# A change to a kernel

A Trainium2 kernel in raw Bass. Each change is traced through the code before it is run; then its result is given, and at the end why.

## The inputs

From the reference program:

~~~python
D_MODEL = 1024
BATCH = 1
SEQ = 256
DEPTH = 1
DEC_BATCH = 8
DEC_SEQ = 8
PAST_LEN = 1024
PAGE_SIZE = 128
D_CONV = D_MODEL // 2
N_HEADS = 8
QK_NOPE_DIM = 64
QK_ROPE_DIM = 32
QK_DIM = QK_NOPE_DIM + QK_ROPE_DIM
V_DIM = 64
D_ATTN = N_HEADS * V_DIM
D_MIX = D_CONV + D_ATTN
Q_LORA_RANK = 3 * D_MODEL // 8
KV_LORA_RANK = D_MODEL // 4
D_IN = 2 * D_CONV + Q_LORA_RANK + KV_LORA_RANK + QK_ROPE_DIM
CONV_WIDTH = 31
N_EXPERTS = 32
TOP_K = 4
D_EXPERT = D_MODEL
SWIGLU_LIMIT = 7.0
SWIGLU_ALPHA = 1.702
ROPE_THETA = 10000.0
Q_BLOCK = 128
EXPERT_BLOCK = 128
NORM_EPS = 1e-6
ATTN_SCALE = QK_DIM ** -0.5
kernel_name = "hymba_conformer_mla_moe_step"
~~~

The reference program's inputs, by name, type and shape:

~~~text
x_prompt: float32 [1, 256, 1024]
x_sample: float32 [8, 8, 1024]
cache_kv_latent: float32 [1, 81, 128, 256]
cache_k_rope: float32 [1, 81, 128, 32]
state_conv: float32 [1, 8, 30, 512]
page_table: int32 [8, 8]
norm_mix: float32 [1, 1024]
w_in: float32 [1, 1024, 1696]
norm_q_lat: float32 [1, 384]
w_uq: float32 [1, 384, 8, 96]
norm_kv_lat: float32 [1, 256]
w_ukv: float32 [1, 256, 8, 128]
norm_qk_q: float32 [1, 80]
norm_qk_k: float32 [1, 80]
conv_w: float32 [1, 31, 512]
conv_b: float32 [1, 512]
conv_ln_g: float32 [1, 512]
conv_ln_b: float32 [1, 512]
norm_out_conv: float32 [1, 512]
norm_out_attn: float32 [1, 512]
w_out: float32 [1, 1024, 1024]
norm_ffn: float32 [1, 1024]
w_router: float32 [1, 1024, 32]
b_router: float32 [1, 32]
w_gate_up: float32 [1, 32, 1024, 2048]
b_gate_up: float32 [1, 32, 2048]
w_down: float32 [1, 32, 1024, 1024]
b_down: float32 [1, 32, 1024]
~~~

## The kernel

This version passes the check below. Parts that the changes do not touch are left out, as marked.

~~~python
import concourse.bass as bass
from concourse import mybir
from concourse.alu_op_type import AluOpType as ALU
from contextlib import ExitStack
F32 = mybir.dt.float32
I32 = mybir.dt.int32
U32 = mybir.dt.uint32
ACT = mybir.ActivationFunctionType
X_AXIS = mybir.AxisListType.X
D = 1024
KD = D // 128
SEQ, DEC_B, DEC_T = 256, 8, 8
NS = DEC_B * DEC_T
# ... lines 14 to 16 left out
NC = len(CHUNKS)
DC = 512
CC = DC // 128
W = 31
H, DN, DR, DV = 8, 64, 32, 64
# ... lines 22 to 24 left out
PAGE, PAGES = 128, 8
POOL_PAGES = 81
NE, TOPK = 32, 4
DE = 1024
LIMIT, ALPHA = 7.0, 1.702
EPS = 1e-6
SCALE = DQ ** -0.5
# ... lines 32 to 39 stand in the diff
SEG = W + DEC_T
SEG0 = W - 1 + SEQ
# ... lines 42 to 58 stand in the diff
                n *= d
            v = sb[0:rows, off:off + n]
            if len(dims) == 2:
                v = v.rearrange("p (a b) -> p a b", a=dims[0])
            if len(dims) == 3:
                v = v.rearrange("p (a b c) -> p a b c", a=dims[0], b=dims[1])
# ... lines 65 to 76 stand in the diff
            nonlocal o
            o += n
            return o - n
        ql = view(take(NC * QL), NC, QL)
        ckvT = view(take(2 * T), 2, T)
# ... lines 82 to 108 left out
        cos = view(take(NC * 16), NC, 16)
        sin = view(take(NC * 16), NC, 16)
# ... lines 111 to 128 left out
        conv_t = view(R_W + 8192 + 1024, NC, DC)
        attn_t = view(R_W + 8192 + 2560, NC, DC)
        assert 8192 + 2560 + 1536 <= 13568
        o = R_W
        xn2 = view(take(NC * D), NC, D)
        xg = view(take(KD * 128), KD, 128)
        ysb = view(take(2 * 512), 2, 512)
        sel = view(take(NC * 128), NC, 128)
        selg = view(take(NC * 192), NC, 192)
# ... lines 138 to 144 stand in the diff
        wk = view(take(2 * 512), 2, 512)
        wv = view(take(2 * 512), 2, 512)
        R_C = take(CC * GLU_W)
# ... lines 148 to 154 stand in the diff
        lgT = view(take(384), 384)[0:NE]
# ... lines 156 to 163 stand in the diff
        upper = cst[:, C_UP:C_UP + 128]
        ones = cst[:, C_ONE:C_ONE + 128]
        causal3 = cst[:, C_CAUS:C_CAUS + 384]
        iota = cst[:, C_IOTA:C_IOTA + 64]
        pidx = cst[:, C_PIDX:C_PIDX + 1]
        eps = cst[:, C_EPS:C_EPS + 1]
        one_row = cst[:, C_ONE0:C_ONE0 + 64]
        cw = own("cw", [128, 32 * CC])
        gc = own("gc", [128, 31])
# ... lines 173 to 187 left out
        krn = own("krn", [128, NS])
        pm = own("pm", [128, 2, 2])
        psm = own("psm", [128, 2, 2])
        rsm = own("rsm", [128, 2, 2])
        wr = own("wr", [128, KD, NE])
        br = own("br", [128, NE])
        v8 = own("v8", [128, NC, 8])
        i8 = own("i8", [128, NC, 8], U32)
# ... lines 196 to 203 stand in the diff
        sems = {}
        def S(name):
            if name not in sems:
                sems[name] = ctx.enter_context(nc.semaphore(name))
            return sems[name]
        def bc(ap, shape, axis):
            return ap.unsqueeze(axis).broadcast_to(shape)
# ... lines 211 to 217 left out
        def _(sp):
            sp.dma_start(X[:, 0:2, :], x_prompt[0].rearrange("(c p) d -> p c d", p=128)).then_inc(S("x_in"), 16)
            sp.dma_start(X[0:NS, 2, :], x_sample.rearrange("b t d -> (b t) d")).then_inc(S("x_in"), 16)
            sp.wait_ge(S("g_in"), 80)
            sp.wait_ge(S("st_in"), 32)
            for cols, arrived in ((slice(2 * DC, D_IN), "win_in"), (slice(0, 2 * DC), "winc_in")):
                for kk in range(2):
                    sp.dma_start(win[:, 4 * kk:4 * kk + 4, cols],
                                 w_in[0, 512 * kk:512 * kk + 512, cols].rearrange("(k p) n -> p k n", p=128)).then_inc(S(arrived), 16)
            w4 = w_ukv[0].rearrange("(l p) h d -> l p h d", p=128)
            for l in range(2):
                sp.dma_start(wk[:, l, :].rearrange("p (h d) -> p h d", h=H), w4[l][:, :, 0:DN]).then_inc(S("wkv_in"), 16)
                sp.dma_start(wv[:, l, :].rearrange("p (h d) -> p h d", h=H), w4[l][:, :, DN:128]).then_inc(S("wkv_in"), 16)
            sp.dma_start(wuq, w_uq[0].rearrange("(k p) h d -> p k (h d)", p=128)).then_inc(S("wuq_in"), 16)
            def load_pages(n, t, first):
                pages = [sp.value_load(pt_sb[0:1, bass.ds(n * PAGES + j, 1)], min_val=0, max_val=POOL_PAGES - 1)
                         for j in range(PAGES)]
                if not first:
                    sp.wait_ge(S("ck_used"), n - 1)
                for j, page in enumerate(pages):
                    arrived = S(f"ck_in{t}" if j < PAGES // 2 else f"ck2_in{t}")
                    sp.dma_start(ck[t][:, j, LAT:CROW],
                                 cache_kv[0, bass.ds(page, 1)].rearrange("a p c -> p (a c)")).then_inc(arrived, 16)
                    sp.dma_start(ck[t][:, j, 0:DR],
                                 cache_kr[0, bass.ds(page, 1)].rearrange("a p c -> p (a c)")).then_inc(arrived, 16)
            sp.wait_ge(S("pt_in"), 16)
            sp.wait_ge(S("proj_done"), 3 + 2 * CC)
# ... lines 245 to 260 stand in the diff
            sp.wait_ge(S("ck_used"), DEC_B)
            sp.dma_start(lng, conv_ln_g[0:1].partition_broadcast(128)).then_inc(S("ln_in"), 16)
# ... lines 263 to 301 stand in the diff
            sp.wait_ge(S("y_out"), 32)
# ... lines 303 to 308 stand in the diff
            for t in (m1, dg, pn, qrT):
                pool.memset(t[:], 0.0)
            pool.memset(ckv[:], 0.0)
            pool.drain()
            pool.memset(X[NS:128, 2, :], 0.0)
# ... lines 314 to 337 left out
            pool.dma_start(lat_s[0].rearrange("b t d -> (b t) d"), ckv[0:NS, 2, LAT:CROW]).then_inc(S("out"), 16)
            pool.dma_start(rope_s[0].rearrange("b t d -> (b t) d"), ckv[0:NS, 2, 0:DR]).then_inc(S("out"), 16)
# ... lines 340 to 346 left out
            def rope_squares(n, t, first):
# ... lines 348 to 351 left out
                pool.tensor_tensor(sqr[:], ck[t][:, :, 0:DR], ck[t][:, :, 0:DR], ALU.mult).then_inc(S("sqr"), 1)
# ... lines 353 to 356 left out
            def tap_products(c):
                pool.tensor_tensor(s_prod.rearrange("p (s q) j -> p s q j", s=DEC_B), windows(c),
                                   cw[:, 0:W * CC].rearrange("p (j c) -> p c j", c=CC)[:, bass.ds(c, 1), :].unsqueeze(1)
                                   .broadcast_to([128, DEC_B, DEC_T, W]), ALU.mult).then_inc(S("s_prod"), 1)
# ... lines 361 to 372 left out
            pool.memset(bdn, 0.0)
            pool.memset(lgT[:], 0.0)
            pool.memset(GT[:], 0.0)
            pool.drain()
            pool.memset(xn2[NS:128, 2, :], 0.0)
# ... lines 378 to 385 stand in the diff
        def _(pe):
            def mm(out, lhsT, rhs, a, b):
                return pe.matmul(out, lhsT, rhs, start=a, stop=b)
            def tr(out, in_, n=128):
                return pe.transpose(out, in_, ident[0:n, 0:n])
            pe.wait_ge(S("cst_in"), 16)
            pe.wait_ge(S("rows_in"), 16 * 7)
            tr(PS[7][:, 0:124], rows1[:], 124)
            tr(PS[7][:, 128:159], rows2[:], 31).then_inc(S("gains_T"), 1)
# ... lines 395 to 459 left out
            for c in ORDER:
                n = CHUNKS[c][1]
                for j in range(3):
                    dst = PS[3][:, 320 + NS * j:320 + NS * j + NS] if c == 2 else PS[4 + c][:, 128 * j:128 * j + n]
# ... lines 464 to 496 left out
            mm(PS[2][0:NS, :], krn[:], qrT[:], False, True).then_inc(S("s_new"), 1)
            kv_up(2)
            for i in range(4):
                c, src = ((0, kt), (0, qt), (1, kt), (1, qt))[i]
# ... lines 501 to 522 left out
            def part_max(n):
                pe.wait_ge(S("m_part"), n + 1)
                tr(PS[6][:, 0:128], m1[:]).then_inc(S("m_T"), 1)
            def part_spread(n):
                pe.wait_ge(S("m_diag"), n + 1)
                mm(PS[6][:, 128:256], ones, dg[:], True, True).then_inc(S("m_all"), 1)
            def part_out(n, t):
# ... lines 530 to 532 left out
                mm(PS[7][0:64, 0:260], pn[:], ckv[:, 2, ONE:CROW], False, True).then_inc(S("ck_used"), 1)
# ... lines 534 to 538 left out
            def sequence(n, t, first):
                pair = n - t
                def transposes(b):
# ... lines 542 to 548 left out
                    tr(PS[b % 2][:, 256:384], ck[t][:, b, 0:128]).then_inc(S("c_T"), 1)
# ... lines 550 to 553 left out
                for b in range(PAGES):
# ... lines 555 to 569 left out
                    mm(half, cT[:, b % 2, 256:384], qrT[:, cols], False, True).then_inc(S("scores"), 1)
# ... lines 571 to 588 left out
            def p_scores(h):
# ... lines 590 to 592 left out
                mm(PS[h % 2][:, 128:384], qT[0:DQ, h, 128:256], kT[0:DQ, h, :], True, True).then_inc(S("p_sc"), 1)
# ... lines 594 to 600 left out
            def p_out(h):
# ... lines 602 to 607 left out
                mm(PS[4 + h % 2][:, 128:256], pT[h % 2][:, 2, :], vt[:, 1, v], False, True).then_inc(S("p_out"), 1)
# ... lines 609 to 658 left out
            for c in range(NC):
                pe.wait_ge(S("mixT"), 4 + c)
                for hf in range(2):
                    merge(c, hf, range(4)).then_inc(S("merged"), 1)
# ... lines 663 to 674 left out
            for k in range(KD):
                last = mm(PS[2][0:NE, 0:T], wr[:, k, :], xT[:, k, :], k == 0, k == KD - 1)
            last.then_inc(S("route_mm"), 1)
            pe.wait_ge(S("lgT"), 1)
            for c in range(NC):
                last = tr(PS[3][:, 32 * c:32 * c + 32], lgT[:, 128 * c:128 * c + 128], 32)
# ... lines 681 to 713 stand in the diff
                    for c in range(NC):
# ... lines 715 to 741 stand in the diff
                for c in range(NC):
                    for hf in range(2):
                        q = 2 * c + hf
                        if q >= 3:
# ... lines 746 to 752 stand in the diff
                    last = tr(PS[4][:, 128 * c:128 * c + 128], hsb[:, 128 * c:128 * c + 128])
                last.then_inc(S("h_tr"), 1)
# ... lines 755 to 780 stand in the diff
                for c in range(NC):
                    tr(PS[4][:, 128 * c:128 * c + 128], selg[:, c, 0:128])
                    last = tr(PS[7][:, 128 * c:128 * c + 128], selg[:, c, 64:192])
# ... lines 784 to 790 stand in the diff
        def _(act):
            act.dma_start(cst[:], c_pack).then_inc(S("cst_in"), 16)
            act.dma_start(rows2[0:8, :], norm_mix[0].rearrange("(k p) -> k p", p=128)).then_inc(S("rows_in"), 16)
            act.dma_start(rows2[8:11, :], norm_q_lat[0].rearrange("(k p) -> k p", p=128)).then_inc(S("rows_in"), 16)
            act.dma_start(rows2[11:15, :], conv_b[0].rearrange("(k p) -> k p", p=128)).then_inc(S("rows_in"), 16)
# ... lines 796 to 799 left out
            act.dma_start(cos[:], c_cos).then_inc(S("rope_in"), 16)
            act.dma_start(sin[:], c_sin).then_inc(S("rope_in"), 16)
            act.dma_start(gkv[:], norm_kv_lat[0:1].partition_broadcast(128)).then_inc(S("g_in"), 16)
            for g, src in ((gqk, norm_qk_q), (gkk, norm_qk_k)):
                act.dma_start(g[:, 0:80], src[0:1].partition_broadcast(128)).then_inc(S("g_in"), 16)
                act.dma_start(g[:, 80:96], src[0:1, 64:80].partition_broadcast(128)).then_inc(S("g_in"), 16)
# ... lines 806 to 830 left out
            root(rs[:, 0:3], ss[:, 0:3], 1 / D).then_inc(S("root"), 1)
# ... lines 832 to 846 left out
            def q_copy(i):
# ... lines 848 to 851 left out
                for hb in range(2):
                    src = PS[4 + hb][0:n, 0:384].rearrange("p (h d) -> p h d", h=4)
                    copy(q[:, 4 * hb:4 * hb + 4, 0:DN], src[:, :, 0:DN]).then_inc(S("q_nope"), 1)
# ... lines 855 to 890 left out
            act.nop().then_inc(S("rows_ev"), 1)
# ... lines 892 to 894 left out
            def probs(n, t):
                act.wait_ge(S("s_sub"), n + 1)
                act.activation(s_all[t], s_all[t], ACT.Exp, scale=SCALE)
                act.activation(pn[0:NS, :], pn[0:NS, :], ACT.Exp, scale=SCALE).then_inc(S("probs"), 1)
# ... lines 899 to 927 left out
            def p_exp(h):
# ... lines 929 to 936 left out
                act.nop().then_inc(S("p_exp"), 1)
# ... lines 938 to 987 left out
            n_iter = act.value_load(tab[0:1, 0:1], min_val=NE // 2, max_val=MAX_ITER)
# ... lines 989 to 999 left out
        def _(dve):
            def tt(out, a, b, op):
                return dve.tensor_tensor(out, a, b, op)
            def ts(out, a, s1, s2=None, op0=ALU.mult, op1=ALU.mult):
                return dve.tensor_scalar(out, a, s1, s2, op0, op1) if s2 is not None else dve.tensor_scalar(out, a, s1, None, op0)
# ... lines 1005 to 1074 left out
            def q_rotate(i):
# ... lines 1076 to 1078 left out
                for hb in range(2):
# ... lines 1080 to 1083 left out
                    cs, sn = (z[0:n, c, :].unsqueeze(1).unsqueeze(1).broadcast_to([n, 4, 2, 16]) for z in (cos, sin))
# ... lines 1085 to 1133 left out
            for i, c in enumerate(ORDER):
                r, n = CHUNKS[c]
                dve.wait_ge(S("ql_T"), i + 1)
                src = PS[3][:, 320:512] if c == 2 else PS[4 + c][:, 0:384]
# ... lines 1138 to 1169 left out
            for b in range(8):
                c, hb, dst = b // 4, b % 2, (kT, qT)[b // 2 % 2]
# ... lines 1172 to 1174 left out
            def scale_half(n, t, half):
                dve.wait_ge(S("rk"), 2 * n + half + 1)
                dve.wait_ge(S("scores"), n * PAGES + 4 * half + 4)
                src = PS[4 + half][:, :].rearrange("p (b c) -> p b c", b=4)[:, :, 64 * t:64 * t + 64]
# ... lines 1179 to 1181 left out
            def maxima(n, t):
# ... lines 1183 to 1186 left out
                tt(m1[0:NS, 0:64], m1[0:NS, 0:64], snew[0:NS, bass.ds(n * 64, 64)], ALU.max).then_inc(S("m_part"), 1)
            def diagonal(n):
# ... lines 1189 to 1191 left out
                ts(dg[0:64, 0:64], ident[0:64, 0:64], mx[0:64, 0:1]).then_inc(S("m_diag"), 1)
            def subtract(n, t):
                dve.wait_ge(S("m_all"), n + 1)
                tt(s_all[t], s_all[t], bc(PS[6][:, 128:192], [128, PAGES, 64], 1), ALU.subtract)
                tt(pn[0:NS, :], snew[0:NS, bass.ds(n * 64, 64)], PS[6][0:NS, 128:192], ALU.subtract).then_inc(S("s_sub"), 1)
            def normalise(n):
# ... lines 1198 to 1200 left out
                ts(ocn[0:64], PS[7][0:64, 4:260], rden[0:64, 0:1]).then_inc(S("oc_n"), 1)
            def keep(n):
                dve.wait_ge(S("oc_T"), n + 1)
                dst = ocT.rearrange("p l (h x) -> p l h x", h=H)[:, :, :, bass.ds(n * DEC_T, DEC_T)]
                dve.tensor_copy(dst, PS[6][:, 256:512].rearrange("p (l x) -> p l x", l=2)[:, :, 0:64].rearrange("p l (h q) -> p l h q", h=H)).then_inc(S("ocT"), 1)
# ... lines 1206 to 1209 left out
            def sequence(n, t, first, chunk=None):
                for b in range(PAGES):
                    m = n * PAGES + b
                    dve.wait_ge(S("sq"), m + 1)
                    dve.tensor_reduce(s8[:, b, :], sqk[b % 2].rearrange("p (h d) -> p h d", h=H), X_AXIS, ALU.add).then_inc(S("kss"), 1)
                    if b % 4 == 3:
                        half = b // 4
                        if b == 3:
                            dve.wait_ge(S("sqr"), n + 1)
                            dve.tensor_reduce(rss[:], sqr[:], X_AXIS, ALU.add).then_inc(S("rss_done"), 1)
                        dve.drain()
                        h8 = s8[:, 4 * half:4 * half + 4, :]
                        tt(h8, h8, bc(rss[:, 4 * half:4 * half + 4], [128, 4, H], 2), ALU.add).then_inc(S("ss_half"), 1)
# ... lines 1223 to 1236 left out
                    if chunk is not None and b == 7:
                        dve.wait_ge(S("s_prod"), chunk + 1)
                        dve.tensor_reduce(acc[:, bass.ds(chunk, 1), SEQ:T].rearrange("p a b -> p (a b)"), s_prod,
                                          X_AXIS, ALU.add).then_inc(S("s_sum"), 1)
# ... lines 1241 to 1247 left out
            tt(acc[:, :, SEQ:T], acc[:, :, SEQ:T], bc(g_cb[:], [128, CC, NS], 2), ALU.add).then_inc(S("conv_done"), 1)
# ... lines 1249 to 1253 left out
            def p_scores(h):
# ... lines 1255 to 1257 left out
                tt(pr[h % 2], PS[h % 2][:, 0:384].rearrange("p (a b) -> p a b", a=3),
                   causal3.rearrange("p (a b) -> p a b", a=3), ALU.add).then_inc(S("p_s"), 1)
# ... lines 1260 to 1263 left out
                ts(pm[:, h % 2, :], pm[:, h % 2, :], -SCALE).then_inc(S("p_m"), 1)
            def p_rows(h):
# ... lines 1266 to 1272 left out
                dve.engine_nop().then_inc(S("p_o"), 1)
# ... lines 1274 to 1279 left out
            dve.tensor_copy(attn_t[0:NS, 2, :], PS[7][0:NS, :]).then_inc(S("attn_done"), 1)
# ... lines 1281 to 1288 left out
            for c, (r, n) in enumerate(CHUNKS):
                ts(attn_t[0:n, c, :], attn_t[0:n, c, :], rs[0:n, c:c + 1]).then_inc(S("attn_n"), 1)
            dve.wait_ge(S("root"), 3)
            for c in range(NC):
                ts(conv_t[:, c, :], PS[(6, 7, 3)[c]][:, :], mv[:, c, 0:1], rs[:, 3 + c:4 + c], ALU.subtract, ALU.mult).then_inc(S("ln"), 1)
# ... lines 1294 to 1297 left out
            tt(conv_t, conv_t, bc(lnb, [128, NC, DC], 1), ALU.add).then_inc(S("ln"), 1)
            def mix(i):
                kind, c = i // 3, i % 3
# ... lines 1301 to 1303 left out
                tt(xT[:, k:k + 4, r:r + n], PS[(0, 1, 2, 6, 7, 6)[i]][:, :].rearrange("p (a b) -> p a b", a=4)[:, :, 0:n],
                   bc((g_oa if kind == 0 else g_oc)[:], [128, 4, n], 2), ALU.mult).then_inc(S("mixT"), 1)
# ... lines 1306 to 1313 left out
            tt(conv_t, conv_t, ez, ALU.mult).then_inc(S("ln"), 1)
            dve.wait_ge(S("root"), 4)
            for c in range(NC):
                ts(conv_t[:, c, :], conv_t[:, c, :], rs[:, 6 + c:7 + c]).then_inc(S("conv_n"), 1)
            for i in range(3, 6):
                mix(i)
            for c, (r, n) in enumerate(CHUNKS):
                for hf in range(2):
                    dve.wait_ge(S("merged"), 2 * c + hf + 1)
                    xs = X[0:n, c, 512 * hf:512 * hf + 512]
                    last = tt(xs, xs, PS[(4, 0, 2)[c] + hf][0:n, :], ALU.add)
                dve.drain()
                dve.engine_nop().then_inc(S("h_rows"), 1)
            dve.wait_ge(S("root"), 5)
            for c, (r, n) in enumerate(CHUNKS):
                ts(xn2[0:n, c, :], X[0:n, c, :], rs[0:n, 9 + c:10 + c]).then_inc(S("xn2"), 1)
            for g in range(6):
# ... lines 1331 to 1333 left out
                tt(xT[:, k:k + 4, r:r + n], PS[(0, 1, 4, 5, 6, 7)[g]][:, :].rearrange("p (a b) -> p a b", a=4)[:, :, 0:n],
                   bc(g_ffn[:, k:k + 4], [128, 4, n], 2), ALU.mult).then_inc(S("hT"), 1)
            dve.wait_ge(S("route_mm"), 1)
            dve.wait_ge(S("moe_zero"), 1)
            dve.tensor_copy(lgT[:, 0:T], PS[2][0:NE, 0:T]).then_inc(S("lgT"), 1)
            dve.wait_ge(S("route_mm"), 2)
            tt(lg[:], PS[3][:, 0:NC * NE].rearrange("p (c e) -> p c e", c=NC), bc(br[:], [128, NC, NE], 1), ALU.add)
            dve.drain()
            for c in range(NC):
                dve.max(v8[:, c, :], lg[:, c, :])
            dve.drain()
            for c in range(NC):
                dve.max_index(i8[:, c, :], v8[:, c, :], lg[:, c, :])
# ... lines 1347 to 1423 stand in the diff
                    pos = posI[:, :, bass.ds(2 * i + t, 1)].broadcast_to([128, NC, SLOTS])
                    last = tt(sel[:, :, 64 * t:64 * t + 64], bc(iota, [128, NC, SLOTS], 1), pos, ALU.is_equal)
                dve.drain()
                dve.engine_nop().then_inc(S("sel"), 1)
            def select_gates(i):
                for c in range(NC):
                    pos = [posI[:, c, bass.ds(2 * i + t, 1)] for t in range(2)]
                    gat = [gateI[:, c, bass.ds(2 * i + t, 1)] for t in range(2)]
# ... lines 1432 to 1434 left out
                dve.engine_nop().then_inc(S("selg"), 1)
            def take_tokens(v):
                dve.wait_ge(S("gathered"), v)
                for j in range(2):
                    tt(xg[:, 4 * j:4 * j + 4, :], PS[5 + j][:, :].rearrange("p (a b) -> p a b", a=4),
                       bc(g_ffn[:, 4 * j:4 * j + 4], [128, 4, 128], 2), ALU.mult)
                dve.drain()
                dve.engine_nop().then_inc(S("xg"), 1)
            def swiglu(i, t):
                dve.wait_ge(S("gu_done"), 2 * i + t + 1)
                ts(gsb_, PS[0][:, :], LIMIT, None, ALU.min).then_inc(S("g_min"), 1)
                ts(usb_, PS[1][:, :], -LIMIT, LIMIT, ALU.max, ALU.min).then_inc(S("gu_ev"), 1)
                dve.drain()
                dve.scalar_tensor_tensor(usb_, usb_, 1.0, gsb_, ALU.add, ALU.mult)
                dve.drain()
                dve.wait_ge(S("sig"), 2 * i + t + 1)
                tt(hsb, usb_, sgb_, ALU.mult).then_inc(S("h"), 1)
            def add_rows(v):
                for q in range(6):
# ... lines 1454 to 1463 stand in the diff
                select(i + 1)
                swiglu(i, 0)
                add_rows(i)
                swiglu(i, 1)
                dve.wait_ge(S("sel_T"), i + 1)
                select_gates(i + 1)
                take_tokens(i + 2)
            add_rows(n_iter)
            dve.drain()
            dve.engine_nop().then_inc(S("y_done"), 1)
# ... lines 1474 to 1479 left out
def _constants():
# ... lines 1481 to 1483 left out
    pack = np.zeros((128, C_W), f)
# ... lines 1485 to 1489 left out
    pack[:, C_CAUS + 256:C_CAUS + 384] = later
    pack[:, C_IOTA:C_IOTA + 64] = np.arange(64)
    pack[:, C_PIDX] = i
    pack[:, C_EPS] = EPS
    pack[0, C_ONE0:C_ONE0 + 64] = 1
    pos = np.zeros(NC * 128, f)
    pos[:SEQ] = np.arange(SEQ)
    pos[SEQ:T] = np.tile(PAGE * PAGES + np.arange(DEC_T), DEC_B)
# ... lines 1498 to 1504 stand in the diff
    from concourse import mybir as _mybir
    from concourse.bass_utils import run_bass_kernel_spmd as _run
    nc = _bacc.Bacc("TRN2", target_bir_lowering=False, num_devices=1)
    arrays, args = {}, []
    for name in _INS:
        a = _np.ascontiguousarray(inputs[name])
        arrays[f"in_{name}_dram"] = a
        args.append(nc.dram_tensor(f"in_{name}_dram", a.shape, _mybir.dt.from_np(a.dtype), kind="ExternalInput").ap())
# ... lines 1513 to 1519 stand in the diff
    return tuple(r.results[0][f"out_{i}_dram"] for i in range(len(_OUTS)))
~~~

## The check

Each version is built for the chip and then run in the instruction-level simulator with its race detector on. The run must end, and the outputs must be finite and agree with the reference within bounds. A version can fail by a data race, a semaphore race, a deadlock, NaN or inf, wrong values, a read of memory that it has not written, or a refusal by the build. The simulator fills memory that was never written with NaN and refuses most reads of bytes that still belong to an earlier tile.

## Change 1, to the kernel above

~~~diff
--- before.py
+++ after.py
@@ -32,8 +32,9 @@
 BIG = 4096.0
 SLOTS = 64
 OVER = 20
-OVER_W = 64
-ITEMS = NE + OVER_W
+ITEMS = 64
+EXTRA_AT = NE // 2
+TAB_ST, TAB_E, TAB_W = 1, 64, 128
 MAX_ITER = (NE + OVER) // 2
 ONE, LAT = DR, DR + 4
 CROW = LAT + KVL
@@ -42,17 +43,22 @@
 GLU_W = SEG0 + DEC_B * SEG
 C_ID, C_UP, C_ONE, C_CAUS, C_IOTA, C_PIDX, C_EPS, C_ONE0 = 0, 128, 256, 384, 768, 832, 833, 834
 C_W = 834 + 64
+R_GU, R_DN = 0, 16384
+R_X = R_DN + 8192
+R_W = R_X + 3072
+R_M = R_W + 13568
+ARENA_W = R_M + 8544
+PARTS = [R_GU, R_GU + 8192, R_DN, ARENA_W - 8192]
 def decoder_layer(nc, ins, consts, outs):
     (x_prompt, x_sample, cache_kv, cache_kr, state_conv, page_table, norm_mix, w_in, norm_q_lat,
      w_uq, norm_kv_lat, w_ukv, norm_qk_q, norm_qk_k, conv_w, conv_b, conv_ln_g, conv_ln_b,
      norm_out_conv, norm_out_attn, w_out, norm_ffn, w_router, b_router, w_gate_up, b_gate_up,
      w_down, b_down) = ins
-    c_pack, c_cos, c_sin = consts
+    c_pack, c_cos, c_sin, c_odd = consts
     y_p, y_s, lat_p, rope_p, conv_p, lat_s, rope_s, conv_s = outs
     ctx = ExitStack()
     with ctx:
-        arena_w = 16384 + 8192 + 3072 + 13568 + 8544
-        sb = ctx.enter_context(nc.sbuf_tensor("arena", [128, arena_w], F32))
+        sb = ctx.enter_context(nc.sbuf_tensor("arena", [128, ARENA_W], F32))
         def view(off, *dims, rows=128):
             n = 1
             for d in dims:
@@ -65,12 +71,8 @@
             return v
         def own(name, shape, dt=F32):
             return ctx.enter_context(nc.sbuf_tensor(name, shape, dt))
-        R_GU, R_DN = 0, 16384
-        R_X = R_DN + 8192
-        R_W = R_X + 3072
-        R_M = R_W + 13568
-        gu_ring = view(R_GU, KD, 2 * DE)
-        dn_ring = view(R_DN, KD, D)
+        parts = PARTS
+        dn_w = view(parts[2], KD, D)
         X = view(R_X, NC, D)
         o = R_GU
         def take(n):
@@ -138,7 +140,8 @@
         selT = view(take(2 * NC * 128), 2, NC * 128)
         posI = view(take(NC * ITEMS), NC, ITEMS)
         gateI = view(take(NC * ITEMS), NC, ITEMS)
-        bias = [view(take(2 * DE), 2 * DE) for _ in range(2)]
+        bias = view(take(2 * DE), 2 * DE)
+        gsb = [view(take(512), 512) for _ in range(5)]
         assert o <= R_M
         o = R_M
         xT = view(take(KD * T), KD, T)
@@ -148,7 +151,6 @@
         glu = view(R_C, CC, GLU_W)
         acc = view(take(CC * 384), CC, 384)
         xn = view(R_C, NC, D)
-        gsb = [view(R_C + 512 * i, 512) for i in range(5)]
         bdn = view(R_M + KD * T, D)
         assert take(0) - R_M <= 8544, take(0) - R_M
         o = R_C + 3 * 512
@@ -156,8 +158,9 @@
         GT = view(take(384), 384)
         posT = view(take(384), 384)[0:NE]
         extra = view(take(128), 128)[0:NE]
-        rel, tmpP, P = (view(take(64), 64)[0:NE] for _ in range(3))
-        lg, M, G, eq = (view(take(NC * NE), NC, NE) for _ in range(4))
+        before, begun, tmpP, P = (view(take(64), 64)[0:NE] for _ in range(4))
+        lg, M, G = (view(take(NC * NE), NC, NE) for _ in range(3))
+        eq = view(take(NC * TOPK * NE), NC, TOPK * NE).rearrange("p c (k e) -> p c k e", k=TOPK)
         assert o <= R_M + 8544, o
         cst = own("cst", [128, C_W])
         ident = cst[:, C_ID:C_ID + 128]
@@ -196,8 +199,9 @@
         i8f = own("i8f", [128, NC, 8])
         gate4 = own("gate4", [128, NC, TOPK])
         gsum = own("gsum", [128, NC])
-        tab_f = own("tab_f", [1, 80])
-        tab = own("tab", [1, 80], I32)
+        tab_f = own("tab_f", [1, TAB_W])
+        tab = own("tab", [1, TAB_W], I32)
+        odd_tab = own("odd_tab", [1, NE], I32)
         st6 = own("st6", [128, 6])
         mv = own("mv", [128, NC, 2])
         PS = [ctx.enter_context(nc.psum_tensor(f"bank{i}", [128, 512], F32)) for i in range(8)]
@@ -245,16 +249,20 @@
             load_pages(0, 0, True)
             load_pages(1, 1, True)
             sp.dma_start(wout, w_out[0].rearrange("(k p) n -> p k n", p=128)).then_inc(S("wout_in"), 16)
-            def gu_slot(e, j):
-                sp.dma_start(gu_ring[:, 2 * j:2 * j + 2, :],
-                             w_gate_up[0, bass.ds(e, 1), 256 * j:256 * j + 256]
-                             .rearrange("a (k p) n -> p k (a n)", p=128)).then_inc(S(f"gu_in{j}"), 16)
-            def dn_slot(e, j):
-                sp.dma_start(dn_ring[:, 4 * j:4 * j + 4, :],
-                             w_down[0, bass.ds(e, 1), 512 * j:512 * j + 512]
-                             .rearrange("a (k p) n -> p k (a n)", p=128)).then_inc(S(f"dn_in{j}"), 16)
-            def bias_row(e, t):
-                sp.dma_start(bias[t][0:1, :], b_gate_up[0, bass.ds(e, 1), :]).then_inc(S(f"bias_in{t}"), 16)
+            def weights(e, g, u):
+                at = parts[3 if g == 0 and e[1] else g] + 4096 * u
+                dst = sb[:, at:at + 4096]
+                if g < 2:
+                    rows = 512 * g + 256 * u
+                    src = w_gate_up[0, bass.ds(e[0], 1), rows:rows + 256]
+                    arrived = f"gu_in{2 * g + u}"
+                else:
+                    src = w_down[0, bass.ds(e[0], 1), 512 * u:512 * u + 512]
+                    arrived = f"dn_in{u}"
+                k = 2 if g < 2 else 4
+                sp.dma_start(dst.rearrange("p (k n) -> p k n", k=k), src.rearrange("a (k p) n -> p k (a n)", p=128)).then_inc(S(arrived), 16)
+            def bias_row(e):
+                sp.dma_start(bias[0:1, :], b_gate_up[0, bass.ds(e[0], 1), :]).then_inc(S("bias_in"), 16)
             with sp.Fori(1, 4) as i:
                 load_pages(2 * i, 0, False)
                 load_pages(2 * i + 1, 1, False)
@@ -263,39 +271,32 @@
             sp.dma_start(lnb, conv_ln_b[0:1].partition_broadcast(128)).then_inc(S("ln_in"), 16)
             sp.wait_ge(S("attn_done"), 1)
             sp.wait_ge(S("out"), 16 * 14)
-            for j in range(4):
-                gu_slot(0, j)
-            dn_slot(0, 0)
-            dn_slot(0, 1)
+            for g in range(3):
+                for u in range(2):
+                    weights((0, 0), g, u)
             sp.wait_ge(S("moe_zero"), 1)
-            bias_row(0, 0)
-            def item(n, e, t):
-                if isinstance(n, int) and n < 2:
-                    pass
-                else:
-                    sp.wait_ge(S(f"bias_used{t}"), (n - t) // 2 if isinstance(n, int) else n_half[0])
-                bias_row(e, t)
-                for j in range(4):
-                    sp.wait_ge(S(f"gu_used{j}" if j < 3 else "gu_done"), n)
-                    gu_slot(e, j)
-                for j in range(2):
-                    sp.wait_ge(S("dn_used0" if j == 0 else "dn_done"), n)
-                    dn_slot(e, j)
-            n_half = [None]
-            item(1, 1, 1)
+            bias_row((0, 0))
+            used = ["gu_used0", "gu_used1", "gu_used2", "gu_done", "dn_used0", "dn_done"]
+            def expert(e, first=False):
+                begin = sp.value_load(tab[0:1, bass.ds(e[0] + TAB_ST, 1)], min_val=1, max_val=ITEMS - 1)
+                if not first:
+                    before_ = sp.value_load(tab[0:1, bass.ds(e[0] + (TAB_ST - 1), 1)], min_val=1, max_val=ITEMS - 1)
+                for u in range(2):
+                    if not first:
+                        sp.wait_ge(S(used[u]), before_)
+                    weights(e, 0, u)
+                sp.wait_ge(S("bias_used"), begin)
+                bias_row(e)
+                for g in (1, 2):
+                    for u in range(2):
+                        sp.wait_ge(S(used[2 * g + u]), begin)
+                        weights(e, g, u)
+            sp.wait_ge(S("table"), 1)
+            sp.wait_ge(S("ybias"), 6)
+            expert((1, 1), True)
             with sp.Fori(1, NE // 2) as i:
-                n_half[0] = i
-                item(2 * i, 2 * i, 0)
-                item(2 * i + 1, 2 * i + 1, 1)
-            sp.wait_ge(S("table"), 1)
-            n_iter = sp.value_load(tab[0:1, 0:1], min_val=NE // 2, max_val=MAX_ITER)
-            with sp.If(n_iter > NE // 2):
-                with sp.Fori(NE // 2, n_iter) as i:
-                    n_half[0] = i
-                    for t in range(2):
-                        e = sp.value_load(tab[0:1, bass.ds(2 * i + (t + 1 - NE), 1)], min_val=0, max_val=NE - 1)
-                        item(2 * i + t, e, t)
-                sp.nop()
+                for u in range(2):
+                    expert((2 * i + u, u))
             sp.wait_ge(S("y_done"), 1)
             sp.dma_start(y_p[0].rearrange("(c p) d -> p c d", p=128), X[:, 0:2, :]).then_inc(S("y_out"), 16)
             sp.dma_start(y_s.rearrange("b t d -> (b t) d"), X[0:NS, 2, :]).then_inc(S("y_out"), 16)
@@ -303,6 +304,7 @@
         @block.gpsimd
         def _(pool):
             pool.dma_start(pt_sb[:], page_table.rearrange("(a b) p -> a (b p)", a=1)).then_inc(S("pt_in"), 16)
+            pool.dma_start(odd_tab[:], c_odd).then_inc(S("odd_in"), 16)
             for t in (ss, rs):
                 pool.memset(t[:], 0.0)
             pool.memset(cw[:, W * CC:32 * CC], 0.0).then_inc(S("zeroed"), 1)
@@ -378,8 +380,7 @@
             pool.drain()
             pool.memset(ysb, 0.0).then_inc(S("y_ev"), 2)
             pool.memset(selT, 0.0).then_inc(S("selT"), 1)
-            pool.memset(bias[0], 0.0)
-            pool.memset(bias[1], 0.0).then_inc(S("moe_zero"), 1)
+            pool.memset(bias, 0.0).then_inc(S("moe_zero"), 1)
             pool.wait_ge(S("moe_zero"), 1)
             pool.dma_start(bdn[0:NE, :], b_down[0]).then_inc(S("bdn_in"), 16)
         @block.tensor
@@ -681,33 +682,41 @@
             last.then_inc(S("route_mm"), 1)
             pe.wait_ge(S("routed"), 1)
             for c in range(NC):
+                last = mm(PS[1][0:NE, 0:128], M[:, c, :], ones, c == 0, c == NC - 1)
+            last.then_inc(S("route_mm"), 1)
+            for c in range(NC):
                 for cc in range(c + 1):
                     last = mm(PS[0][:, 32 * c:32 * c + 32], upper if cc == c else ones, M[:, cc, :], cc == 0, cc == c)
-            for c in range(NC):
-                last = mm(PS[1][0:NE, 0:128], M[:, c, :], ones, c == 0, c == NC - 1)
             last.then_inc(S("route_mm"), 1)
             pe.wait_ge(S("routed"), 2)
-            mm(PS[2][0:NE, 0:128], upper[0:NE, 0:NE], extra[:], True, True)
-            mm(PS[4][0:1, 0:128], ones[0:NE, 0:1], extra[:], True, True).then_inc(S("route_mm"), 1)
-            for c in range(NC):
-                tr(PS[5][0:NE, 128 * c:128 * c + 128], posI[:, c, 0:NE])
+            mm(PS[4][0:NE, 0:128], ones[0:NE, 0:NE], extra[:], True, True).then_inc(S("route_mm"), 1)
+            pe.wait_ge(S("routed"), 3)
+            for c in range(NC):
+                tr(PS[5][0:NE, 128 * c:128 * c + 128], lg[:, c, :])
                 last = tr(PS[6][0:NE, 128 * c:128 * c + 128], G[:, c, :])
             last.then_inc(S("route_mm"), 1)
-            pe.wait_ge(S("routed"), 3)
             pe.wait_ge(S("routed"), 4)
+            mm(PS[2][0:NE, 0:128], upper[0:NE, 0:NE], extra[:], True, True)
+            mm(PS[4][0:1, 128:160], extra[:, 0:1], upper[0:NE, 0:NE], True, True)
+            mm(PS[4][0:1, 256:384], ones[0:NE, 0:1], extra[:], True, True).then_inc(S("route_mm"), 1)
+            def y_bias(q):
+                c, hf = q // 2, q % 2
+                mm(PS[(0, 1, 2, 4, 0, 1)[q]][:, :], GT[:, 128 * c:128 * c + 128], bdn[:, 512 * hf:512 * hf + 512], True, True)\
+                    .then_inc(S("y_bias"), 1)
+            pe.wait_ge(S("routed"), 5)
+            pe.wait_ge(S("bdn_in"), 16)
+            y_bias(0)
+            y_bias(1)
+            pe.wait_ge(S("routed"), 6)
+            mm(PS[6][0:1, 384:448], ones[0:NE, 0:1], begun[:], True, True)
             for c in range(NC):
                 cs = slice(128 * c, 128 * c + 128)
                 mm(PS[7][:, 64 * c:64 * c + 64], posT[:, cs], P[:], True, False)
                 mm(PS[7][:, 64 * c:64 * c + 64], ones[0:NE, :], tmpP[:], False, True)
-                mm(PS[3][:, 64 * c:64 * c + 64], GT[0:NE, cs], P[:], True, True)
-            mm(PS[4][0:1, 128:192], pidx[0:NE, :], P[:], True, True).then_inc(S("route_mm"), 1)
-            pe.wait_ge(S("bdn_in"), 16)
-            for c in range(NC):
-                for hf in range(2):
-                    if 2 * c + hf >= 2:
-                        pe.wait_ge(S("ybias"), 2 * c + hf - 1)
-                    mm(PS[hf][:, :], GT[:, 128 * c:128 * c + 128], bdn[:, 512 * hf:512 * hf + 512], True, True)\
-                        .then_inc(S("y_bias"), 1)
+                last = mm(PS[3][:, 64 * c:64 * c + 64], GT[0:NE, cs], P[:], True, True)
+            last.then_inc(S("route_mm"), 1)
+            y_bias(2)
+            y_bias(3)
             def gather(v):
                 pe.wait_ge(S("sel"), v)
                 for k in range(KD):
@@ -715,27 +724,38 @@
                         last = mm(PS[5 + k // 4][:, 128 * (k % 4):128 * (k % 4) + 128],
                                   xn2[:, c, 128 * k:128 * k + 128], sel[:, c, :], c == 0, c == NC - 1)
                 last.then_inc(S("gathered"), 1)
-            def gate_up(i, t):
+            def item(i, t):
+                e = pe.value_load(tab[0:1, bass.ds(2 * i + (t + TAB_E), 1)], min_val=0, max_val=NE - 1)
+                return e, pe.value_load(odd_tab[0:1, bass.ds(e, 1)], min_val=0, max_val=1)
+            def gate_up(i, t, e, odd):
                 n = 2 * i + t
                 if t == 0:
                     pe.wait_ge(S("xg"), i + 1)
-                pe.wait_ge(S(f"bias_in{t}"), 16 * i + 16)
+                pe.wait_ge(S("bias_in"), 16 * e + 16)
                 pe.wait_ge(S("gu_ev"), n + 1)
                 xs = [xg[:, k, 64 * t:64 * t + 64] for k in range(KD)]
                 for q in range(4):
                     last = mm(PS[q // 2][64 * (q % 2):64 * (q % 2) + 64, :], one_row,
-                              bias[t][:, 512 * q:512 * q + 512], True, False)
-                last.then_inc(S(f"bias_used{t}"), 1)
-                for k in range(KD):
+                              bias[:, 512 * q:512 * q + 512], True, False)
+                last.then_inc(S("bias_used"), 1)
+                def rows(k, part):
                     if k % 2 == 0:
-                        pe.wait_ge(S(f"gu_in{k // 2}"), 32 * i + 16 * t + 16)
+                        pe.wait_ge(S(f"gu_in{k // 2}"), 16 * e + 16)
                     for q in range(4):
-                        last = mm(PS[q // 2][64 * (q % 2):64 * (q % 2) + 64, :], xs[k],
-                                  gu_ring[:, k, 512 * q:512 * q + 512], False, k == KD - 1)
+                        at = parts[part] + 2048 * (k % 4) + 512 * q
+                        last = mm(PS[q // 2][64 * (q % 2):64 * (q % 2) + 64, :], xs[k], sb[:, at:at + 512], False, k == KD - 1)
                     if k == KD - 1:
                         last.then_inc(S("gu_done"), 1)
-                    if k % 2 == 1 and k < KD - 1:
+                    elif k % 2 == 1:
                         last.then_inc(S(f"gu_used{k // 2}"), 1)
+                with pe.If(odd < 1):
+                    for k in range(4):
+                        rows(k, 0)
+                with pe.If(odd > 0):
+                    for k in range(4):
+                        rows(k, 3)
+                for k in range(4, KD):
+                    rows(k, 1)
             def combine(v):
                 pe.wait_ge(S("selT"), v + 1)
                 pe.wait_ge(S("y_ev"), 2 * v + 2)
@@ -746,7 +766,7 @@
                             pe.wait_ge(S("y_add"), 6 * v + q - 2)
                         mm(PS[5 + q % 3][:, :], selT[:, hf, 128 * c:128 * c + 128], ysb[:, hf, :], True, True)\
                             .then_inc(S("combined"), 1)
-            def down(i, t):
+            def down(i, t, e):
                 n = 2 * i + t
                 pe.wait_ge(S("h"), n + 1)
                 for c in range(4):
@@ -755,26 +775,31 @@
                 pe.wait_ge(S("h_ev"), n + 1)
                 for k in range(KD):
                     if k % 4 == 0:
-                        pe.wait_ge(S(f"dn_in{k // 4}"), 32 * i + 16 * t + 16)
+                        pe.wait_ge(S(f"dn_in{k // 4}"), 16 * e + 16)
                     lhsT = hT[:, 128 * (k % 4) + 64 * (k // 4):128 * (k % 4) + 64 * (k // 4) + 64]
                     for hf in range(2):
                         p = 64 * (t ^ hf)
-                        last = mm(PS[2 + hf][p:p + 64, :], lhsT, dn_ring[:, k, 512 * hf:512 * hf + 512], k == 0, k == KD - 1)
+                        last = mm(PS[2 + hf][p:p + 64, :], lhsT, dn_w[:, k, 512 * hf:512 * hf + 512], k == 0, k == KD - 1)
                     if k == 3:
                         last.then_inc(S("dn_used0"), 1)
                 last.then_inc(S("dn_done"), 1)
             gsb_, usb_, sgb_, hsb, hT = gsb
+            pe.wait_ge(S("moe_zero"), 1)
+            pe.wait_ge(S("odd_in"), 16)
+            pe.wait_ge(S("table"), 1)
+            gather(1)
+            for q in (4, 5):
+                pe.wait_ge(S("ybias"), q - 3)
+                y_bias(q)
             pe.wait_ge(S("ybias"), 6)
-            pe.wait_ge(S("tab_ev"), 1)
-            pe.wait_ge(S("moe_zero"), 1)
-            gather(1)
-            pe.wait_ge(S("table"), 1)
             n_iter = pe.value_load(tab[0:1, 0:1], min_val=NE // 2, max_val=MAX_ITER)
             with pe.Fori(0, n_iter) as i:
-                gate_up(i, 0)
+                e0, odd0 = item(i, 0)
+                gate_up(i, 0, e0, odd0)
                 combine(i)
-                down(i, 0)
-                gate_up(i, 1)
+                down(i, 0, e0)
+                e1, odd1 = item(i, 1)
+                gate_up(i, 1, e1, odd1)
                 pe.wait_ge(S("selg"), i + 1)
                 pe.wait_ge(S("h_ev"), 2 * i + 1)
                 pe.wait_ge(S("y_add"), 6 * i + 6)
@@ -784,7 +809,7 @@
                 last.then_inc(S("sel_T"), 1)
                 gather(i + 2)
                 pe.wait_ge(S("selT"), i + 2)
-                down(i, 1)
+                down(i, 1, e1)
             pe.wait_ge(S("xg"), n_iter + 1)
             combine(n_iter)
         @block.scalar
@@ -1347,77 +1372,74 @@
             tt(gate4[:], v8[:, :, 0:TOPK], v8[:, :, 0:1].broadcast_to([128, NC, TOPK]), ALU.subtract).then_inc(S("gate_d"), 1)
             dve.drain()
             dve.tensor_copy(i8f[:], i8[:])
-            dve.memset(M[:], 0.0)
-            dve.memset(G[:], 0.0)
+            dve.drain()
+            four = [128, NC, TOPK, NE]
+            for c in range(NC):
+                tt(eq[:, c], bc(iota[:, 0:NE], [128, TOPK, NE], 1), i8f[:, c, 0:TOPK].unsqueeze(2).broadcast_to([128, TOPK, NE]),
+                   ALU.is_equal)
             dve.wait_ge(S("gate_e"), 1)
             dve.tensor_reduce(gsum[:], gate4[:], X_AXIS, ALU.add)
             dve.drain()
             dve.reciprocal(gsum[:], gsum[:])
+            dve.tensor_reduce(M[:], eq.rearrange("p c k e -> p c e k"), X_AXIS, ALU.add)
             dve.drain()
             tt(gate4[:], gate4[:], bc(gsum[:], [128, NC, TOPK], 2), ALU.mult)
-            dve.drain()
-            full = [128, NC, NE]
-            for k in range(TOPK):
-                tt(eq[:], bc(iota[:, 0:NE], full, 1), i8f[:, :, k:k + 1].broadcast_to(full), ALU.is_equal)
-                dve.drain()
-                tt(M[:], M[:], eq[:], ALU.add)
-                dve.drain()
-                tt(eq[:], eq[:], gate4[:, :, k:k + 1].broadcast_to(full), ALU.mult)
-                dve.drain()
-                tt(G[:], G[:], eq[:], ALU.add)
-                dve.drain()
             dve.memset(M[NS:128, 2, :], 0.0)
-            dve.memset(G[NS:128, 2, :], 0.0)
             dve.drain()
             dve.engine_nop().then_inc(S("routed"), 1)
-            dve.wait_ge(S("moe_zero"), 1)
+            for c in range(NC):
+                tt(eq[:, c], eq[:, c], gate4[:, c, :].unsqueeze(2).broadcast_to([128, TOPK, NE]), ALU.mult)
+            dve.drain()
+            dve.tensor_reduce(G[:], eq.rearrange("p c k e -> p c e k"), X_AXIS, ALU.add)
             dve.wait_ge(S("route_mm"), 3)
-            first = posI[:, :, 0:NE]
-            dve.scalar_tensor_tensor(first, PS[0][:, 0:NC * NE].rearrange("p (c e) -> p c e", c=NC), BIG, M[:], ALU.add, ALU.mult)
-            dve.tensor_copy(gateI[:, :, 0:NE], G[:])
             cnt = PS[1][0:NE, 0:128]
             ts(extra[:], cnt, float(SLOTS), None, ALU.is_gt)
             for b in range(2, T // SLOTS):
                 dve.drain()
                 dve.scalar_tensor_tensor(extra[:], cnt, float(SLOTS * b), extra[:], ALU.is_gt, ALU.add)
-            dve.drain()
-            ts(first, first, -BIG, None, ALU.add)
+            dve.memset(G[NS:128, 2, :], 0.0)
             dve.drain()
             dve.engine_nop().then_inc(S("routed"), 1)
+            ts(tmpP[:, 0:OVER // 2], iota[0:NE, 0:OVER // 2], 2.0, 1.0, ALU.mult, ALU.add)
+            ts(begun[:, 0:1], pidx[0:NE, :], float(EXTRA_AT), None, ALU.is_equal)
             dve.wait_ge(S("route_mm"), 4)
-            tt(rel[:], iota[0:NE, :], PS[2][0:NE, 0:64], ALU.subtract)
-            dve.drain()
-            ts(P[:], rel[:], 0.0, None, ALU.is_ge)
-            tt(tmpP[:], rel[:], extra[:, 0:64], ALU.is_lt)
-            dve.drain()
-            tt(P[:], P[:], tmpP[:], ALU.mult)
-            ts(rel[:], rel[:], -float(SLOTS), BIG - SLOTS, ALU.mult, ALU.add)
-            dve.drain()
-            tt(tmpP[:], rel[:], P[:], ALU.mult)
-            ts(tab_f[0:1, 66:80], iota[0:1, 0:14], 2.0)
-            dve.drain()
-            tt(tab_f[0:1, 66:80], tab_f[0:1, 66:80], PS[4][0:1, 0:14], ALU.is_lt)
-            dve.drain()
-            dve.tensor_reduce(tab_f[0:1, 0:1], tab_f[0:1, 66:80], X_AXIS, ALU.add).then_inc(S("routed"), 1)
-            dve.drain()
-            ts(tab_f[0:1, 0:1], tab_f[0:1, 0:1], float(NE // 2), None, ALU.add)
+            dve.scalar_tensor_tensor(lg[:], PS[0][:, 0:NC * NE].rearrange("p (c e) -> p c e", c=NC), BIG, M[:], ALU.add, ALU.mult)
+            dve.drain()
+            ts(lg[:], lg[:], -BIG, None, ALU.add).then_inc(S("routed"), 1)
             dve.wait_ge(S("route_mm"), 5)
+            tt(P[:, 0:OVER // 2], tmpP[:, 0:OVER // 2], PS[4][0:NE, 0:OVER // 2], ALU.is_equal)
+            dve.drain()
+            dve.tensor_reduce(before[:, 0:1], P[:, 0:OVER // 2], X_AXIS, ALU.add)
+            dve.drain()
+            tt(before[:, 0:1], before[:, 0:1], begun[:, 0:1], ALU.mult)
+            dve.drain()
+            ts(extra[:], extra[:], before[:, 0:1], None, ALU.add).then_inc(S("routed"), 1)
+            dve.wait_ge(S("route_mm"), 6)
             dve.tensor_copy(posT[:], PS[5][0:NE, 0:384])
             dve.tensor_copy(GT[0:NE, :], PS[6][0:NE, 0:384])
             dve.drain()
             dve.engine_nop().then_inc(S("routed"), 1)
-            dve.wait_ge(S("route_mm"), 6)
-            dve.tensor_copy(tab_f[0:1, 1:65], PS[4][0:1, 128:192])
-            dve.drain()
-            dve.tensor_copy(tab[0:1, 0:65], tab_f[0:1, 0:65]).then_inc(S("table"), 1)
-            ts(posI[:, :, NE:ITEMS], PS[7][:, 0:192].rearrange("p (c i) -> p c i", c=NC), -BIG, None, ALU.add)
-            dve.tensor_copy(gateI[:, :, NE:ITEMS], PS[3][:, 0:192].rearrange("p (c i) -> p c i", c=NC))
-            dve.drain()
-            dve.engine_nop().then_inc(S("tab_ev"), 1)
-            for q in range(6):
-                dve.wait_ge(S("y_bias"), q + 1)
-                xs = X[:, q // 2, 512 * (q % 2):512 * (q % 2) + 512]
-                tt(xs, xs, PS[q % 2][:, :], ALU.add).then_inc(S("ybias"), 1)
+            dve.wait_ge(S("route_mm"), 7)
+            dve.scalar_tensor_tensor(before[:], PS[2][0:NE, 0:64], pidx[0:NE, :], iota[0:NE, :], ALU.add, ALU.subtract)
+            tt(tab_f[0:1, TAB_ST:TAB_ST + NE], PS[4][0:1, 128:128 + NE], iota[0:1, 0:NE], ALU.add)
+            ts(tab_f[0:1, 0:1], PS[4][0:1, 256:257], 0.5, float(NE // 2), ALU.mult, ALU.add)
+            dve.drain()
+            ts(tmpP[:], before[:], extra[:, 0:1], 0.0, ALU.add, ALU.is_ge)
+            ts(begun[:], before[:], 0.0, None, ALU.is_le)
+            dve.drain()
+            tt(P[:], tmpP[:], begun[:], ALU.mult)
+            ts(before[:], before[:], float(SLOTS), BIG, ALU.mult, ALU.add)
+            dve.drain()
+            tt(tmpP[:], before[:], P[:], ALU.mult).then_inc(S("routed"), 1)
+            dve.wait_ge(S("route_mm"), 8)
+            ts(tab_f[0:1, TAB_E:TAB_E + 64], PS[6][0:1, 384:448], -1.0, None, ALU.add)
+            dve.drain()
+            dve.tensor_copy(tab[0:1, 0:TAB_ST + NE], tab_f[0:1, 0:TAB_ST + NE])
+            dve.tensor_copy(tab[0:1, TAB_E:TAB_W], tab_f[0:1, TAB_E:TAB_W])
+            ts(posI, PS[7][:, 0:192].rearrange("p (c i) -> p c i", c=NC), -BIG, None, ALU.add)
+            dve.tensor_copy(gateI, PS[3][:, 0:192].rearrange("p (c i) -> p c i", c=NC))
+            dve.drain()
+            dve.engine_nop().then_inc(S("table"), 1)
             gsb_, usb_, sgb_, hsb, hT = gsb
             def select(i):
                 for t in range(2):
@@ -1454,10 +1476,18 @@
                     dve.wait_ge(S("combined"), 6 * v + q + 1)
                     xs = X[:, q // 2, 512 * (q % 2):512 * (q % 2) + 512]
                     tt(xs, xs, PS[5 + q % 3][:, :], ALU.add).then_inc(S("y_add"), 1)
+            def add_bias(q):
+                dve.wait_ge(S("y_bias"), q + 1)
+                xs = X[:, q // 2, 512 * (q % 2):512 * (q % 2) + 512]
+                tt(xs, xs, PS[(0, 1, 2, 4, 0, 1)[q]][:, :], ALU.add).then_inc(S("ybias"), 1)
+            select(0)
+            add_bias(0)
+            add_bias(1)
+            take_tokens(1)
+            for q in range(2, 6):
+                add_bias(q)
             dve.engine_nop().then_inc(S("gu_ev"), 1)
-            select(0)
             select_gates(0)
-            take_tokens(1)
             n_iter = dve.value_load(tab[0:1, 0:1], min_val=NE // 2, max_val=MAX_ITER)
             with dve.Fori(0, n_iter) as i:
                 dve.wait_ge(S("gathered"), i + 1)
@@ -1498,7 +1528,8 @@
     freq = f(10000.0) ** (-np.arange(16, dtype=f) / f(16))
     ang = pos[:, None] * freq[None, :]
     tabs = [np.ascontiguousarray(t(ang).reshape(NC, 128, 16).transpose(1, 0, 2)).astype(f) for t in (np.cos, np.sin)]
-    return {"pack": pack, "cos": tabs[0], "sin": tabs[1]}
+    odd = (np.arange(NE, dtype=np.int32) % 2).reshape(1, NE)
+    return {"pack": pack, "cos": tabs[0], "sin": tabs[1], "odd": odd}
 def kernel(**inputs):
     import numpy as _np
     import concourse.bacc as _bacc
@@ -1513,7 +1544,7 @@
     consts = []
     for name, a in _constants().items():
         arrays[f"const_{name}_dram"] = a
-        consts.append(nc.dram_tensor(f"const_{name}_dram", a.shape, _mybir.dt.float32, kind="ExternalInput").ap())
+        consts.append(nc.dram_tensor(f"const_{name}_dram", a.shape, _mybir.dt.from_np(a.dtype), kind="ExternalInput").ap())
     outs = [nc.dram_tensor(f"out_{i}_dram", s, _mybir.dt.float32, kind="ExternalOutput").ap() for i, s in enumerate(_OUTS)]
     decoder_layer(nc, args, consts, outs)
     r = _run(nc, [arrays], core_ids=[0])
~~~

### Trace

1. Hunks in order.
 - Constants: `ITEMS = 64`, `EXTRA_AT = 16`, table offsets `TAB_ST`, `TAB_E`, `TAB_W`, and `PARTS` of four 8192-word weight areas.
 - Views: `gu_ring`/`dn_ring` give way to `parts`/`dn_w`; there is one `bias`, `gsb` moves into the R_W area, `before`/`begun` are new, `eq` grows, and `tab` widens to 128. `odd_tab` is new.
 - SP: `weights`, `bias_row`, `expert`. One load per expert, on `gu_in0..3`, `dn_in0..1` and `bias_in`, gated by `gu_used*`, `gu_done`, `dn_*` and `bias_used`.
 - Pool: a DMA on `odd_in`, one `bias` memset.
 - PE: routing matmuls in banks 0 to 7, `y_bias(q)`, `item`, `gate_up` with two `If` blocks, `down`.
 - DVE: routing arithmetic, `table`, `add_bias`, earlier `select(0)` and `take_tokens(1)`.
 - Host: the constant `odd` and its dtype.

2. Space in R_W, in words: 3072+1024+1024+384+576+768+192+192+2048+2560 = 11840, against 13568. The `assert o <= R_M` holds. `gsb` lands at 9280..11840, over old `conv_t`/`attn_t` bytes. Its first write is in `swiglu`, long after the merge, so it does not collide. From R_C+1536 the small views take 3*384+128+4*64+3*96+384 = 2208 words, and the passing layout keeps its closing assert. The start of R_C depends on left-out lines only in part; `xT` 2560, `wk`/`wv` and the assert give room of 8544.

3. Routing counters. PE posts `route_mm` 3 (bank 1), 4 (bank 0), 5 (bank 4), 6 (banks 5, 6), 7 (banks 2, 4), 8 (banks 6, 7, 3). DVE waits 3, 4, 5, 6, 7, 8 before reading exactly those banks. DVE posts `routed` 1 (M), 2 (extra, G), 3 (lg), 4 (rounded extra), 5 (posT, GT), 6 (P, tmpP, begun); PE waits each in turn. No cycle appears.

4. Does the item arithmetic hold? `extra` counts thresholds 64, 128, 192 and 256, so at most 4 per expert; 320*4/64 bounds the total at 20. With total 7, `tmpP` holds 1,3,..19, one equality fires, and row 16 gains one: total 8, 40 items, `n_iter` = 4+16 = 20. With total 20, no odd value matches and `n_iter` = 26 = MAX_ITER. `before` = start_e - i. P is 1 when start_e <= i <= start_e+extra_e. For the second item of an expert, `before` = -1, so bank 7 holds rank + 4096 - 64, and `posI` = rank - 64. Items past the end have P = 0 and `posI` = -4096, selecting nothing. The expert number is the column sum of `begun` minus 1. Values are right.

5. Are DVE same-engine reads safe? The dependent steps have `dve.drain()` between them: `before` then `tmpP`/`begun`, then P and the scaled `before`, then the product. `G` is reduced before the drains of the `extra` loop and then its tail is cleared. The removed `moe_zero` wait is covered by the earlier `dve.wait_ge(S("moe_zero"), 1)` before the `lgT` copy.

6. Bias matmuls. `y_bias(0)` and `(1)` use banks 0 and 1 after `routed` 5, past DVE's reads of them. `(2)` and `(3)` use banks 2 and 4 after `routed` 6, past `before` and `tab_f`. `(4)` waits `ybias` 1 and `(5)` waits `ybias` 2, freeing banks 0 and 1. PE does `gather(1)` before those waits; DVE does `select(0)`, two adds, `take_tokens(1)`, then the others. `take_tokens(1)` needs `gathered` 1, which PE posts before y_bias(4). This closes without deadlock.

7. Part 3 covers R_M+352 to the arena's end, over `xT`, `bdn`, `GT`, `P`, `lg` and `eq`. Expert 1 is the first to write it, after `sp.wait_ge(S("table"), 1)` and `sp.wait_ge(S("ybias"), 6)`. Bank results of every reader of those bytes are complete by then; `bdn` and `GT` are covered by `ybias` 6. The overlap is ordered.

8. Buffer reuse. `tab[e + 1]` is start_e and `tab[e]` is start_(e-1). Expert e loads group 0 after `gu_used0/1` >= start_(e-1): every item of experts up to e-2 has left that parity's buffer. Groups 1 and 2 and the bias wait for start_e, so expert e-1 is finished with them. With no extras, e = 2 waits for 1 and then 2; e = 16 for 15 and 16; e = 31 for 30 and 31. Overwriting of live weights is excluded. The PE branches each post `gu_used0` and `gu_used1` once, and exactly one of `odd < 1`, `odd > 0` is taken.

9. Now the arrival side. Can two DMAs on `gu_in0` be in flight while PE waits for the first? Both parities use `arrived = f"gu_in{2 * g + u}"`, with different destinations, parts 0 and 3. Expert 0's load is issued early, posting 16. Expert 1's call is `expert((1, 1), True)`, so `if not first` skips the used wait and the second DMA is issued after `table` and `ybias` only. Neither depends on expert 0's weights having landed. PE's first wait is `pe.wait_ge(S(f"gu_in{k // 2}"), 16 * e + 16)`, for e = 0 the value 16, while up to 32 increments are outstanding.

10. Does a later gate repair that? For e = 2, SP waits `gu_used0` >= start_1, which proves only that expert 0's data was consumed. Expert 1's load on the same semaphore may still be in flight when expert 2's is issued. The intervening waits `bias_used`, `gu_used2`, `gu_done`, `dn_used0` and `dn_done` >= start_1 belong to expert 1's own slots and also prove only expert 0's items. PE's wait for 32 can then be met partly by expert 2's increments. In the middle, e = 16 is issued on start_15, proving expert 14 consumed and not that 15 landed. The same holds for `gu_in1`.

11. Does issue order on the SP queue order them? The Trainium skill's DMA page says completion is not FIFO per issuing engine, that each SDMA engine posts its own +1, and that two in-flight DMAs sharing a semaphore can satisfy a wait before the first has landed; it asks for one semaphore per in-flight slot. The old code had one ring slot per `gu_in` semaphore, reissued only after the use, and `bias_in{t}` and `ck_in{t}` split by buffer. The new code splits the buffer but not the semaphore.

12. The other arrival semaphores: `gu_in2`, `gu_in3`, `dn_in*` and `bias_in` are reissued only after start_e items have consumed the previous load, and each such item waited for that load. At most one is in flight. `odd_in` has one DMA and a PE wait; `odd_tab` is int32, matching the host array's dtype. These close.

13. Weighing. Arithmetic, space, banks and overwrite order all hold. The one fault is `gu_in0`/`gu_in1` shared by the two parities: the increments of experts e and e+1 can both meet PE's wait for expert e, starting with experts 0 and 1. It may not show as wrong numbers on a friendly schedule, yet it leaves a wait that different increments can meet, which a race detector should report. The forecast is a semaphore race, with a pass possible only if the checker takes same-queue DMA completions as ordered.

Verdict before the run: it fails with a semaphore race (chance of passing: 21 in 100).

### Result

The version failed with a semaphore race.

~~~text
SemaphoreRace: PE (I-2342) waits for semaphore $118 gu_in0 >= 16, which can be met by SP (I-792) (incremented it to 16) and also by SP (I-811) (incremented it to 32): on hardware the wait may pass after either.
~~~

## Trying a fix

Steps 9 and 10 found it: `gu_in0 >= 16` is PE's expert 0 wait, I-792 likely expert 0's load, I-811 expert 1's. Each parity needs its own semaphore and count; `gu_in1` has the same slip. Delaying expert 1's load instead would undo the double buffer.

~~~diff
--- before.py
+++ after.py
@@ -256,5 +256,5 @@
                     rows = 512 * g + 256 * u
                     src = w_gate_up[0, bass.ds(e[0], 1), rows:rows + 256]
-                    arrived = f"gu_in{2 * g + u}"
+                    arrived = f"gu_odd{u}" if g == 0 and e[1] else f"gu_in{2 * g + u}"
                 else:
                     src = w_down[0, bass.ds(e[0], 1), 512 * u:512 * u + 512]
@@ -741,5 +741,7 @@
                 def rows(k, part):
                     if k % 2 == 0:
-                        pe.wait_ge(S(f"gu_in{k // 2}"), 16 * e + 16)
+                        landed = f"gu_odd{k // 2}" if part == 3 else f"gu_in{k // 2}"
+                        count = 16 * e + 16 if part == 1 else 8 * e + (8 if part == 3 else 16)
+                        pe.wait_ge(S(landed), count)
                     for q in range(4):
                         at = parts[part] + 2048 * (k % 4) + 512 * q
~~~

Even expert e is load e/2 + 1 on its semaphore, so 8e + 16; odd e is load (e + 1)/2, so 8e + 8. The next load of a parity follows `gu_used` >= start of e + 1, hence every PE wait for e, so no uncounted increment is unordered. The risks are a wrong count, which would deadlock, two more semaphores, and a fault the stop hid. The counts check at 0, 1, 30 and 31, so a pass is likely. Chance of passing: 85 in 100.

The patched version passed the check.

The run confirms both edits together: the semaphore race is gone, and no second fault showed behind it; the patched version was not run on a chip. The patch cures the fault, since each wait now counts loads into its own buffer. It keeps the early load and the routing work, and costs two semaphores. `gu_in1` is mended by the same lines; `gu_in2`, `gu_in3`, `dn_in*` and `bias_in` each serve a single buffer and need no change.

Two sentences of the try are too broad. Only a count that is too high would deadlock; one that is too low would let a wait pass before its load has landed. Delaying expert 1's load until expert 0's items are done would undo the double buffer, but a wait on SP until expert 0's load has landed, repeated for each later expert, would also order the increments and would keep the two buffers (not tried).

## Why change 1 failed

The rule comes from the Trainium skill's DMA page: each engine posts its own +1, so two open DMAs on one semaphore can satisfy a wait before the first has landed. A chip could therefore multiply by weights that have not fully landed (not run). Before the change, `gu_slot` refilled the one buffer only after a wait on its `gu_used` counter (`gu_done` for the last slot), which followed PE's wait for the previous load.

The trace in hindsight. The forecast was right. Steps 9 and 10 decided it, and step 11 tied it to the DMA completion rule. The message names one wait on one semaphore; the overlap on the other semaphore and for later experts rests on the code. The patched version keeps the routing arithmetic, the `ybias` order and the `If` pair, so its pass settles, for this check, the doubts closed in steps 3 to 8 and 12. The allocations near `R_C` that step 2 counts are printed; the definitions of `T` and `CHUNKS` are left out, and the completed build shows that the asserts hold.

To carry over. When a change lets a DMA run ahead of another on the same arrival semaphore, as by splitting one landing buffer into two, check each wait on it: every increment that the wait does not count must be ordered after the wait or after the increments that it counts. Where neither holds, a semaphore for each buffer is one cure, with the wait values recounted for the loads that each semaphore really receives.
